# Two transformer layers with neighbourhood, differential and gated linear attention

A Trainium2 kernel in Tile, and a series of changes to it. Each change is traced through the code, then its result is given.

`run` loads the latent and context streams into the scoped pool `up`, forms the conditioning and first norm, then loops over two layers of `mixer`, `outproj` and `ffn`. Pool `cp` holds constants and the normed activations, split into float32r high and low parts. Pool `wp` streams weight blocks through two buffers, and `gemm` adds three products per block in PSUM. The PSUM tags `g`, `m` and `s` have two slots each and fill all eight banks; ScalarE and VectorE evacuate them, GpSimd takes some SBUF elementwise work, and `od` tiles in DRAM carry head outputs. The scoped pools `up`, `at` and `fp` follow one another in the same SBUF space, and recorded tile dependencies and slot releases order the engines and DMAs.

## The inputs

The reference program's inputs, by name, type and shape:

~~~text
x: float32 [1, 512, 1024]
c: float32 [1, 1024]
ctx: float32 [1, 256, 1024]
c_ctx: float32 [1024]
norm1: float32 [2, 1024]
norm2: float32 [2, 1024]
w_ada: float32 [2, 1024, 6144]
b_ada: float32 [2, 6144]
w_in: float32 [2, 1024, 3104]
qn_a: float32 [2, 64]
kn_a: float32 [2, 64]
rpb_a: float32 [2, 4, 15, 31]
qn_b: float32 [2, 32]
kn_b: float32 [2, 32]
lam_q1: float32 [2, 32]
lam_k1: float32 [2, 32]
lam_q2: float32 [2, 32]
lam_k2: float32 [2, 32]
subln_b: float32 [2, 64]
w_a2_f: float32 [2, 16, 256]
b_a_f: float32 [2, 256]
w_a2_b: float32 [2, 16, 256]
b_a_b: float32 [2, 256]
onorm_c: float32 [2, 128]
w_out: float32 [2, 1024, 1024]
w_g: float32 [2, 1024, 2816]
w_u: float32 [2, 1024, 2816]
conv_w: float32 [2, 3, 2816]
conv_b: float32 [2, 2816]
w_d: float32 [2, 2816, 1024]
~~~

## The kernel

This version passes the check below.

~~~python
import math
from contextlib import ExitStack
import numpy as np
import concourse.bass as bass
import concourse.tile as tile
from concourse import mybir
F32 = mybir.dt.float32
F32R = mybir.dt.float32r
I32 = mybir.dt.int32
U8 = mybir.dt.uint8
AF = mybir.ActivationFunctionType
ALU = mybir.AluOpType
AX = mybir.AxisListType
L = 2
D = 1024
TL = 512
TC = 256
TT = TL + TC
KT = D // 128
NFT = 22
PARTS = ((0, 8), (8, 7), (15, 7))
EPS = 1e-6
NEG = -1e30
GW = 64
LEVELS = (64, 32, 16, 8, 4, 2, 1)
C_N1, C_N2, C_BADA = 0, 8, 16
C_QA, C_KA, C_QB, C_KB, C_SUB, C_ON = 64, 65, 66, 67, 68, 69
C_BA = 70
C_CW, C_CB = 74, 140
C_LAM = 162
NVEC = C_LAM + 128
B_QA, B_KA, B_VA, B_QB, B_KB, B_VB = 0, 2, 4, 6, 8, 10
B_QC, B_KC, B_VC, B_GC = 12, 14, 16, 20
class Lay:
    pass
class Net:
    def __init__(self, tc, A, out, st, dbg=None):
        self.tc, self.A, self.out, self.dbg = tc, A, out, dbg
        nc = self.nc = tc.nc
        self.V, self.S, self.G, self.T = nc.vector, nc.scalar, nc.gpsimd, nc.tensor
        self.cp = st.enter_context(tc.tile_pool(name="cp", bufs=1))
        self.wp = st.enter_context(tc.tile_pool(name="wp", bufs=2))
        self.ps = st.enter_context(tc.tile_pool(name="ps", bufs=2, space=bass.MemoryType.PSUM))
        self.dp = st.enter_context(tc.tile_pool(name="dp", bufs=1, space=bass.MemoryType.DRAM))
    def run(self):
        tc, nc = self.tc, self.nc
        self.setup()
        lays = [self.layer_consts(0)]
        with tc.tile_pool(name="up", bufs=1) as up:
            self.silu_cond(up)
            xs = [up.tile([128, TL], F32, name=f"x{k}") for k in range(KT)]
            cs = [up.tile([128, TC], F32, name=f"c{k}") for k in range(KT)]
            sx, sc = [], []
            for k in range(KT):
                nc.sync.dma_start(out=xs[k], in_=self.A["xT"][k])
                nc.sync.dma_start(out=cs[k], in_=self.A["ctxT"][k])
            for ch in range(8, 16):
                self.ada_chunk(lays[0], ch, up, 4)
            for ch in range(0, 8):
                self.ada_chunk(lays[0], ch, up, 4)
            for k in range(KT):
                q = up.tile([128, TL], F32, name=f"sx{k}")
                self.S.activation(q, xs[k], AF.Square)
                sx.append(q)
                q = up.tile([128, TC], F32, name=f"sc{k}")
                self.S.activation(q, cs[k], AF.Square)
                sc.append(q)
            lays.append(self.layer_consts(1))
            self.late_consts()
            self.norm1(lays[0], up, xs, cs, sx, sc)
        self.dump("xn0", self.axh[3])
        hd = [self.A["xT"][k] for k in range(KT)]
        cd = [self.A["ctxT"][k] for k in range(KT)]
        for l in range(L):
            ly = lays[l]
            last = l == L - 1
            self.mixer(ly, not last, None if last else lays[l + 1])
            with tc.tile_pool(name=f"fp{l}", bufs=1, reuse_waits="tile") as fp:
                hs = [fp.tile([128, TL], F32, name=f"h{k}") for k in range(KT)]
                hc = [fp.tile([128, TC], F32, name=f"hc{k}") for k in range(KT)] if not last else None
                self.outproj(ly, fp, hs, hc, hd, cd)
                if last:
                    self.ffn(ly, fp, hs, hc, None)
                else:
                    nd = [self.dp.tile([128, TL], F32, name=f"hd{k}") for k in range(KT)]
                    accs = self.ffn(ly, fp, hs, hc, nd)
                    hd, cd = nd, None
                    self.norm1(lays[l + 1], fp, hs, hc, accs[0], accs[1])
    def dump(self, name, ap):
        if self.dbg is not None and name in self.dbg:
            self.nc.sync.dma_start(out=self.dbg[name], in_=ap.bitcast(F32) if ap.dtype == F32R else ap)
    def pg(self, n=512):
        return self.ps.tile([128, 512], F32, tag="g", name="pg")[:, :n]
    def pm(self, n=512):
        return self.ps.tile([128, 512], F32, tag="m", name="pm")[:, :n]
    def pz(self, n=1024):
        return self.ps.tile([128, 1024], F32, tag="s", name="pz")[:, :n]
    def const(self, name, shape, dt=F32, src=None):
        t = self.cp.tile(shape, dt, name="k_" + name)
        self.nc.sync.dma_start(out=t, in_=self.A[name] if src is None else src)
        return t
    def setup(self):
        cp = self.cp
        self.ident = self.const("ident", [128, 128])
        self.sel = self.const("sel", [128, 2])
        self.ind = {2: self.const("ind2", [128, 2]), 4: self.const("ind4", [128, 4])}
        self.ones = cp.tile([128, 1], F32, name="ones")
        self.V.memset(self.ones, 1.0)
        self.axh = [cp.tile([128, TL], F32R, name=f"axh{k}") for k in range(KT)]
        self.axl = [cp.tile([128, TL], F32R, name=f"axl{k}") for k in range(KT)]
        self.ach = [cp.tile([128, TC], F32R, name=f"ach{k}") for k in range(KT)]
        self.acl = [cp.tile([128, TC], F32R, name=f"acl{k}") for k in range(KT)]
        self.asb = cp.tile([128, TT], F32, name="asb")
        self.csil = cp.tile([128, KT, 32], F32, name="csil")
    def silu_cond(self, up):
        cc = up.tile([128, KT, 32], F32, name="cc")
        self.nc.sync.dma_start(out=cc, in_=self.A["cc"])
        th = up.tile([128, KT, 32], F32, name="cth")
        self.S.activation(th, cc, AF.Tanh, scale=0.5)
        self.V.scalar_tensor_tensor(out=self.csil, in0=th, scalar=1.0, in1=cc, op0=ALU.add, op1=ALU.mult)
    def late_consts(self):
        self.rot = self.const("rot", [128, 128])
        self.cosT = self.const("cosT", [128, TL])
        self.sinT = self.const("sinT", [128, TL])
        self.cmask = self.const("cmask", [128, TT])
        self.amask = self.const("amask", [128, 7, 128], U8)
    def layer_consts(self, l):
        V, S, cp = self.V, self.S, self.cp
        y = Lay()
        y.l = l
        lam_init = 0.8 - 0.6 * math.exp(-0.3 * l)
        vec = y.vec = self.const(f"vec{l}", [128, NVEC], src=self.A["vec"][l])
        y.ada = [cp.tile([128, KT, 2], F32, name=f"ada{l}_{p}") for p in range(6)]
        g = y.g = cp.tile([128, 4], F32, name=f"gq{l}")
        for i, (c, f) in enumerate(((C_QA, 64 ** -0.5), (C_QB, 32 ** -0.5), (C_SUB, 1.0 - lam_init), (C_ON, 0.5))):
            V.tensor_scalar(out=g[:, i:i + 1], in0=vec[:, c:c + 1], scalar1=f, scalar2=None, op0=ALU.mult)
        lam = cp.tile([128, 2, 32], F32, name=f"lamp{l}")
        lv = vec[:, C_LAM:C_LAM + 128].rearrange("p (a b d) -> p a b d", a=2, b=2)
        V.tensor_tensor(out=lam, in0=lv[:, :, 0, :], in1=lv[:, :, 1, :], op=ALU.mult)
        ls = cp.tile([128, 6], F32, name=f"lams{l}")
        V.tensor_reduce(out=ls[:, 0:2], in_=lam, op=ALU.add, axis=AX.X)
        S.activation(ls[:, 2:4], ls[:, 0:2], AF.Exp)
        V.tensor_tensor(out=ls[:, 4:5], in0=ls[:, 2:3], in1=ls[:, 3:4], op=ALU.subtract)
        V.tensor_scalar(out=ls[:, 5:6], in0=ls[:, 4:5], scalar1=lam_init, scalar2=None, op0=ALU.add)
        y.lam = ls[:, 5:6]
        y.cw = cp.tile([128, 88], F32, name=f"cw{l}")
        V.tensor_scalar(out=y.cw, in0=vec[:, C_CW:C_CW + 88], scalar1=0.5, scalar2=None, op0=ALU.mult)
        return y
    def newton(self, src, n, d):
        V, w = self.V, self.wp
        x = w.tile([128, 64], F32, tag="nx", name="nx")[:, :n]
        V.tensor_scalar(out=x, in0=src, scalar1=1.0 / d, scalar2=EPS, op0=ALU.mult, op1=ALU.add)
        ii = w.tile([128, 64], I32, tag="ni", name="ni")[:, :n]
        V.tensor_scalar(out=ii, in0=x.bitcast(I32), scalar1=1, scalar2=None, op0=ALU.arith_shift_right)
        y = w.tile([128, 64], F32, tag="ny", name="ny")[:, :n]
        V.tensor_scalar(out=y.bitcast(I32), in0=ii, scalar1=-1.0, scalar2=float(0x5F3759DF), op0=ALU.mult, op1=ALU.add)
        t = w.tile([128, 64], F32, tag="nt", name="nt")[:, :n]
        for _ in range(3):
            V.tensor_tensor(out=t, in0=y, in1=y, op=ALU.mult)
            V.scalar_tensor_tensor(out=t, in0=t, scalar=-0.5, in1=x, op0=ALU.mult, op1=ALU.mult)
            V.scalar_tensor_tensor(out=y, in0=t, scalar=1.5, in1=y, op0=ALU.add, op1=ALU.mult)
        return y
    def load_w(self, src, n=1024):
        with self.tc.high_priority(offset=3000):
            raw = self.wp.tile([128, 1024], F32, tag="wr", name="wr")[:, :n]
            self.nc.sync.dma_start(out=raw, in_=src)
            hi = self.wp.tile([128, 1024], F32R, tag="wh", name="wh")[:, :n]
            self.S.copy(hi, raw)
            lo = self.wp.tile([128, 1024], F32R, tag="wl", name="wl")[:, :n]
            self.V.tensor_tensor(out=lo, in0=raw, in1=hi.bitcast(F32), op=ALU.subtract)
        return hi.rearrange("p (k m) -> p k m", m=128), lo.rearrange("p (k m) -> p k m", m=128)
    def gemm(self, ps, w, ah, al):
        wh, wl = w
        n = len(ah)
        for k in range(n):
            self.T.matmul(ps, lhsT=wh[:, k, :], rhs=ah[k], start=(k == 0), stop=False)
            self.T.matmul(ps, lhsT=wh[:, k, :], rhs=al[k], start=False, stop=False)
            self.T.matmul(ps, lhsT=wl[:, k, :], rhs=ah[k], start=False, stop=(k == n - 1))
    def split(self, x, hi, lo, eng=None):
        self.S.copy(hi, x)
        (eng or self.V).tensor_tensor(out=lo, in0=x, in1=hi.bitcast(F32), op=ALU.subtract)
    def ada_chunk(self, y, ch, pool, bufs):
        T = self.T
        ps = self.pm(256)
        for half in range(2):
            raw = pool.tile([128, 4, 256], F32, tag="ar", name="ar", bufs=bufs)
            self.nc.sync.dma_start(out=raw, in_=self.A["w_ada"][y.l, ch, half])
            for j in range(4):
                T.matmul(ps[32 * j:32 * j + 32, :], lhsT=self.csil[:, half * 4 + j, :], rhs=raw[:, j, :],
                         start=(half == 0), stop=(half == 1))
        sb = self.wp.tile([128, 256], F32, tag="asb", name="adasb", bufs=1)
        self.S.copy(sb, ps)
        pt = self.pm(4)
        for m in range(2):
            T.matmul(pt[:, 2 * m:2 * m + 2], lhsT=sb[:, m * 128:(m + 1) * 128], rhs=self.sel, start=True, stop=True)
        part, k0 = ch // 4, (ch % 4) * 2
        b = y.vec[:, C_BADA + part * 8 + k0:C_BADA + part * 8 + k0 + 2]
        self.V.tensor_tensor(out=y.ada[part][:, k0:k0 + 2, :], in0=pt.rearrange("p (a b) -> p a b", b=2),
                             in1=b.unsqueeze(2).to_broadcast([128, 2, 2]), op=ALU.add)
    def norm_bcast(self, accs, T):
        n = T // 128
        st = self.pm(n)
        for t in range(n):
            for i, a in enumerate(accs):
                self.T.matmul(st[:, t:t + 1], lhsT=a[:, t * 128:(t + 1) * 128], rhs=self.ones,
                              start=(i == 0), stop=(i == len(accs) - 1))
        r = self.newton(st, n, D)
        bc = self.pm(T)
        for t in range(n):
            self.T.matmul(bc[:, t * 128:(t + 1) * 128], lhsT=r[:, t:t + 1].to_broadcast([128, 128]),
                          rhs=self.ident, start=True, stop=True)
        return bc
    def make_xn(self, y, pool, hs, accs, s, which, wab):
        V, S, G = self.V, self.S, self.G
        T = (TL, TC)[s]
        ah, al = ((self.axh, self.axl), (self.ach, self.acl))[s]
        coef, shift = y.coef[which], y.ada[3 * which]
        bc = self.norm_bcast(accs, T)
        gates = self.pm(T) if wab is not None else None
        xs = []
        for k in range(KT):
            t1 = pool.tile([128, TL], F32, tag="xt", name="xt", bufs=2)[:, :T]
            V.tensor_tensor(out=t1, in0=hs[k], in1=bc, op=ALU.mult)
            xn = pool.tile([128, TL], F32, tag="xm", name="xm", bufs=5)[:, :T]
            S.activation(xn, t1, AF.Identity, bias=shift[:, k, s:s + 1], scale=coef[:, k, s:s + 1])
            V.tensor_copy(ah[k], xn)
            G.tensor_tensor(out=al[k], in0=xn, in1=ah[k].bitcast(F32), op=ALU.subtract)
            if wab is not None:
                xs.append(xn)
                if k % 4 == 3:
                    for j in range(4):
                        self.T.matmul(gates[32 * j:32 * j + 32, :], lhsT=wab[:, k - 3 + j, :], rhs=xs[j],
                                      start=(k == 3), stop=(k == 7))
                    xs = []
        if wab is not None:
            S.copy(self.asb[:, s * TL:s * TL + T], gates)
    def coefs(self, y, which):
        a = self.cp.tile([128, KT, 2], F32, name=f"mc{y.l}_{which}")
        c0 = (C_N1, C_N2)[which]
        n = y.vec[:, c0:c0 + 8].unsqueeze(2).to_broadcast([128, KT, 2])
        self.V.scalar_tensor_tensor(out=a, in0=y.ada[3 * which + 1], scalar=1.0, in1=n, op0=ALU.add, op1=ALU.mult)
        y.coef[which] = a
    def norm1(self, y, pool, hs, hc, accl, accc):
        cp = self.cp
        y.coef = {}
        y.wab = cp.tile([128, KT, 32], F32, tag="wab", name="wab")
        self.nc.sync.dma_start(out=y.wab, in_=self.A["wab"][y.l])
        y.wa2 = cp.tile([128, 4, 128], F32, tag="wa2", name="wa2")
        self.nc.sync.dma_start(out=y.wa2, in_=self.A["wa2"][y.l])
        self.coefs(y, 0)
        self.make_xn(y, pool, hs, accl, 0, 0, y.wab)
        self.make_xn(y, pool, hc, accc, 1, 0, y.wab)
    def proj(self, y, block, lat=True, ctx=True):
        w = self.load_w(self.A["w_in"][y.l, block])
        a = b = None
        if lat:
            a = self.pg(TL)
            self.gemm(a, w, self.axh, self.axl)
        if ctx:
            b = self.pg(TC)
            self.gemm(b, w, self.ach, self.acl)
        return a, b
    def raw(self, at, ps, perm=False, scale=None):
        S = self.S
        x = at.tile([128, TT], F32, tag="x", name="x", bufs=3)
        a, b = ps
        o = x[:, 0:TL]
        if perm:
            a = a.rearrange("p (r w) -> p w r", w=GW)
            o = o.rearrange("p (w r) -> p w r", w=GW)
        if scale is None:
            S.copy(o, a)
            if b is not None:
                S.copy(x[:, TL:TT], b)
        else:
            S.activation(o, a, AF.Copy, scale=scale)
            if b is not None:
                S.activation(x[:, TL:TT], b, AF.Copy, scale=scale)
        return x
    def head_rms(self, at, xs, G, d):
        n = sum(T // 128 for _, T in xs)
        st = self.pm(n * G)
        i, offs = 0, []
        for x, T in xs:
            sq = at.tile([128, TT], F32, tag="sq", name="sq", bufs=1)[:, :T]
            self.S.activation(sq, x[:, :T], AF.Square)
            offs.append(i)
            rhs = self.ones if G == 1 else self.ind[G]
            for t in range(T // 128):
                self.T.matmul(st[:, i * G:(i + 1) * G], lhsT=sq[:, t * 128:(t + 1) * 128], rhs=rhs, start=True, stop=True)
                i += 1
        return self.newton(st, n * G, d), offs
    def head_bcast(self, r, off, G, T):
        m = 128 // G
        bc = self.pz(T)
        for t in range(T // 128):
            for g in range(G):
                c = (off + t) * G + g
                self.T.matmul(bc[m * g:m * (g + 1), t * 128:(t + 1) * 128], lhsT=r[:, c:c + 1].to_broadcast([128, m]),
                              rhs=self.ident, start=True, stop=True)
        return bc
    def scaled(self, at, x, gain, bc, T, tag="xn", bufs=2):
        o = at.tile([128, TT], F32, tag=tag, name=tag, bufs=bufs)
        self.V.scalar_tensor_tensor(out=o[:, :T], in0=x[:, :T], scalar=gain, in1=bc, op0=ALU.mult, op1=ALU.mult)
        return o
    def to_tokens(self, out, x, n):
        for a in range(0, n, 8):
            m = min(8, n - a)
            tp = self.pz(m * 128)
            for t in range(m):
                self.T.transpose(tp[:, t * 128:(t + 1) * 128], x[:, (a + t) * 128:(a + t + 1) * 128], self.ident)
            self.S.copy(out[:, a:a + m, :], tp.rearrange("p (t f) -> p t f", f=128))
    def diff_pair(self, y, at, pr, ctxq):
        nc, V, S, T = self.nc, self.V, self.S, self.T
        Tq = TT if ctxq else TL
        xq = self.raw(at, self.proj(y, B_QB + pr, ctx=ctxq))
        xk = self.raw(at, self.proj(y, B_KB + pr))
        r, offs = self.head_rms(at, [(xq, Tq), (xk, TT)], 4, 32)
        stacks = []
        for i, (x, Tn, gain) in enumerate(((xq, Tq, y.g[:, 1:2]), (xk, TT, y.vec[:, C_KB:C_KB + 1]))):
            xn = self.scaled(at, x, gain, self.head_bcast(r, offs[i], 4, Tn), Tn)
            rp = self.pz(TL)
            T.matmul(rp, lhsT=self.rot, rhs=xn[:, :TL], start=True, stop=True)
            t1 = at.tile([128, TL], F32, tag="t1", name="t1", bufs=2)
            self.G.tensor_tensor(out=t1, in0=xn[:, :TL], in1=self.cosT, op=ALU.mult)
            V.tensor_tensor(out=xn[:, :TL], in0=rp, in1=self.sinT, op=ALU.mult)
            V.tensor_tensor(out=xn[:, :TL], in0=xn[:, :TL], in1=t1, op=ALU.add)
            hi = at.tile([128, TT], F32R, tag="hi", name="hi", bufs=1)[:, :Tn]
            lo = at.tile([128, TT], F32R, tag="lo", name="lo", bufs=1)[:, :Tn]
            self.split(xn[:, :Tn], hi, lo)
            ss = []
            for c in range(4):
                s = at.tile([128, TT], F32R, tag="st", name="st", bufs=8)[:, :Tn]
                for j, src in enumerate(((hi, hi, lo, lo), (hi, lo, hi, lo))[i]):
                    nc.sync.dma_start(out=s[32 * j:32 * j + 32, :].bitcast(F32), in_=src[32 * c:32 * c + 32, :].bitcast(F32))
                ss.append(s)
            stacks.append(ss)
        qs, ks = stacks
        xv = self.raw(at, self.proj(y, B_VB + pr))
        vt = at.tile([128, 7, 128], F32, tag="vt", name="vt", bufs=1)
        self.to_tokens(vt, xv, 6)
        ob = at.tile([128, TT], F32, tag="ob", name="ob", bufs=1)
        for qt in range(Tq // 128):
            k0, k1 = (0, TT) if qt < 4 else (TL, TT)
            nk = k1 - k0
            wts = []
            for hh in range(2):
                P = at.tile([128, 2, TT], F32, tag="cmp", name="P", bufs=2)
                sm = at.tile([128, 8], F32, tag="sm", name="sm", bufs=4)
                for c in range(2):
                    s = self.pz(nk)
                    lhs = qs[2 * hh + c][:, qt * 128:(qt + 1) * 128]
                    for a in range(k0, k1, 512):
                        b = min(k1, a + 512)
                        T.matmul(s[:, a - k0:b - k0], lhsT=lhs, rhs=ks[2 * hh + c][:, a:b], start=True, stop=True)
                    V.tensor_reduce(out=sm[:, c:c + 1], in_=s, op=ALU.max, axis=AX.X, negate=True)
                    S.activation(P[:, c, :nk], s, AF.Exp, bias=sm[:, c:c + 1], accum_out=sm[:, 2 + c:3 + c])
                V.reciprocal(out=sm[:, 4:6], in_=sm[:, 2:4])
                V.tensor_tensor(out=sm[:, 6:7], in0=sm[:, 5:6], in1=y.lam, op=ALU.mult)
                V.tensor_scalar(out=P[:, 1, :nk], in0=P[:, 1, :nk], scalar1=sm[:, 6:7], scalar2=None, op0=ALU.mult)
                V.scalar_tensor_tensor(out=P[:, 0, :nk], in0=P[:, 0, :nk], scalar=sm[:, 4:5], in1=P[:, 1, :nk],
                                       op0=ALU.mult, op1=ALU.subtract)
                wt = at.tile([128, 6, 128], F32, tag="wt", name="wt", bufs=2)
                self.to_tokens(wt, P[:, 0, :], nk // 128)
                wts.append(wt)
            po = self.pm(128)
            n = nk // 128
            for t in range(n):
                for hh in range(2):
                    T.matmul(po[64 * hh:64 * hh + 64, :], lhsT=vt[:, k0 // 128 + t, 64 * hh:64 * hh + 64], rhs=wts[hh][:, t, :],
                             start=(t == 0), stop=(t == n - 1))
            S.copy(ob[:, qt * 128:(qt + 1) * 128], po)
        r, _ = self.head_rms(at, [(ob, Tq)], 2, 64)
        o = self.scaled(at, ob, y.g[:, 2:3], self.head_bcast(r, 0, 2, Tq), Tq)
        self.spill(y, 2 + pr, o, Tq)
    def spill(self, y, k, o, T, t0=0):
        if k not in y.od:
            y.od[k] = self.dp.tile([128, TT], F32, name=f"od{y.l}_{k}")
        self.nc.sync.dma_start(out=y.od[k][:, t0:t0 + T], in_=o[:, :T])
    def gla_pair(self, y, at, pr, ctxo):
        V, S, G, T = self.V, self.S, self.G, self.T
        qk = at.tile([128, 2, TT], F32, tag="qk", name="qk", bufs=1)
        a, b = self.proj(y, B_QC + pr, ctx=ctxo)
        S.activation(qk[:, 0, :TL], a, AF.Copy, scale=64 ** -0.5)
        if ctxo:
            S.activation(qk[:, 0, TL:], b, AF.Copy, scale=64 ** -0.5)
        a, b = self.proj(y, B_KC + pr)
        S.copy(qk[:, 1, :TL], a)
        S.copy(qk[:, 1, TL:], b)
        vg = []
        for hh in range(2):
            xv = self.raw(at, self.proj(y, B_VC + 2 * pr + hh))
            v = at.tile([128, 6, 128], F32, tag="vg", name="vg", bufs=2)
            self.to_tokens(v, xv, 6)
            vg.append(v)
        B = at.tile([128, 2, TT], F32, tag="B", name="B", bufs=1)
        lt = at.tile([128, 2, TT], F32, tag="cmp", name="lt", bufs=2)
        for d in range(2):
            z = self.pz(TT)
            w = y.wa2[:, 2 * d + pr, :]
            T.matmul(z[:, :TL], lhsT=w, rhs=self.asb[:, :TL], start=True, stop=True)
            T.matmul(z[:, TL:TT], lhsT=w, rhs=self.asb[:, TL:], start=True, stop=True)
            ba = y.vec[:, C_BA + 2 * d + pr:C_BA + 2 * d + pr + 1]
            S.activation(lt[:, d, :], z, AF.Abs, bias=ba)
            V.tensor_scalar(out=B[:, d, :], in0=z, scalar1=ba, scalar2=0.0, op0=ALU.add, op1=ALU.min)
        S.activation(lt, lt, AF.Exp, scale=-1.0)
        S.activation(lt, lt, AF.Ln, bias=self.ones)
        V.tensor_tensor(out=lt, in0=B, in1=lt, op=ALU.subtract)
        cm = self.cmask
        c3 = lambda ap: ap.rearrange("p (c t) -> p c t", t=128)
        V.tensor_tensor_scan(out=B[:, 0, :], data0=cm, data1=lt[:, 0, :], initial=0.0, op0=ALU.mult, op1=ALU.add)
        V.tensor_tensor_scan(out=B[:, 1, ::-1], data0=cm, data1=lt[:, 1, ::-1], initial=0.0, op0=ALU.mult, op1=ALU.add)
        Bc = B.rearrange("p d (c t) -> p d c t", t=128)
        dec = at.tile([128, 2, 6], F32, tag="dec", name="dec", bufs=2)
        S.activation(dec[:, 0, :], Bc[:, 0, :, 127], AF.Exp, scale=1.0 / 16)
        S.activation(dec[:, 1, :], Bc[:, 1, :, 0], AF.Exp, scale=1.0 / 16)
        states = [{}, {}]
        for d, order in ((0, (4, 5, 0, 1, 2, 3)), (1, (5, 4, 3, 2, 1, 0))):
            kh = at.tile([128, TT], F32, tag="xn", name="kh", bufs=2)
            ref = Bc[:, d, :, 127:128] if d == 0 else Bc[:, d, :, 0:1]
            V.tensor_tensor(out=c3(kh), in0=ref.to_broadcast([128, 6, 128]), in1=Bc[:, d], op=ALU.subtract)
            S.activation(kh, kh, AF.Exp, scale=1.0 / 16)
            V.tensor_tensor(out=kh, in0=kh, in1=qk[:, 1, :], op=ALU.mult)
            kt = at.tile([128, 6, 128], F32, tag="wt", name="kt", bufs=2)
            self.to_tokens(kt, kh, 6)
            prev = None
            for i in range(5):
                c = order[i]
                u = self.pm(128)
                for hh in range(2):
                    T.matmul(u[64 * hh:64 * hh + 64, :], lhsT=kt[:, c, 64 * hh:64 * hh + 64], rhs=vg[hh][:, c, :],
                             start=True, stop=True)
                s = at.tile([128, 128], F32, tag="state", name="state", bufs=10)
                if prev is None:
                    S.copy(s, u)
                else:
                    V.scalar_tensor_tensor(out=s, in0=prev, scalar=dec[:, d, c:c + 1], in1=u, op0=ALU.mult, op1=ALU.add)
                states[d][order[i + 1]] = prev = s
        To = TT if ctxo else TL
        for t0, nch in ((0, 4), (TL, 2))[:2 if ctxo else 1]:
            n = nch * 128
            am = at.tile([128, 1024], F32, tag="am", name="am", bufs=1)[:, :2 * n].rearrange("p (h t) -> p h t", h=2)
            for li in range(8):
                if li < 7:
                    lv = LEVELS[li]
                    e = at.tile([128, 2, TT], F32, tag="cmp", name="lv", bufs=2)[:, :, :n]
                    half = lambda ap: ap.rearrange("p (j two n) -> p j two n", two=2, n=lv)
                    bf, bb = half(B[:, 0, t0:t0 + n]), half(B[:, 1, t0:t0 + n])
                    eq, ek = half(e[:, 0, :]), half(e[:, 1, :])
                    shp = [128, n // (2 * lv), lv]
                    rf = bf[:, :, 0, lv - 1:lv].to_broadcast(shp)
                    rb = bb[:, :, 1, 0:1].to_broadcast(shp)
                    eng = G if li in (1, 3) else V
                    eng.tensor_tensor(out=eq[:, :, 1, :], in0=bf[:, :, 1, :], in1=rf, op=ALU.subtract)
                    eng.tensor_tensor(out=eq[:, :, 0, :], in0=bb[:, :, 0, :], in1=rb, op=ALU.subtract)
                    if lv > 1:
                        eng.tensor_tensor(out=ek[:, :, 0, :], in0=rf, in1=bf[:, :, 0, :], op=ALU.subtract)
                        eng.tensor_tensor(out=ek[:, :, 1, :], in0=rb, in1=bb[:, :, 1, :], op=ALU.subtract)
                        S.activation(e, e, AF.Exp, scale=1.0 / 16)
                        V.tensor_tensor(out=e, in0=e, in1=qk[:, :, t0:t0 + n], op=ALU.mult)
                        kc = e[:, 1, :]
                    else:
                        S.activation(e[:, 0, :], e[:, 0, :], AF.Exp, scale=1.0 / 16)
                        V.tensor_tensor(out=e[:, 0, :], in0=e[:, 0, :], in1=qk[:, 0, t0:t0 + n], op=ALU.mult)
                        kc = qk[:, 1, t0:t0 + n]
                    qc = e[:, 0, :]
                else:
                    q2 = at.tile([128, TT], F32, tag="sq", name="q2", bufs=1)[:, :n]
                    S.activation(q2, qk[:, 0, t0:t0 + n], AF.Copy, scale=2.0)
                    qc, kc = q2, qk[:, 1, t0:t0 + n]
                s = self.pz().rearrange("p (h t) -> p h t", h=2)[:, :, :n]
                for c in range(nch):
                    for hh in range(2):
                        T.matmul(s[:, hh, c * 128:(c + 1) * 128], lhsT=kc[64 * hh:64 * hh + 64, c * 128:(c + 1) * 128],
                                 rhs=qc[64 * hh:64 * hh + 64, c * 128:(c + 1) * 128], start=True, stop=True)
                if li == 0:
                    S.copy(am, s)
                else:
                    c4 = lambda ap: ap.rearrange("p h (c t) -> p h c t", t=128)
                    m = self.amask[:, li - 1, :].unsqueeze(1).unsqueeze(1).to_broadcast([128, 2, nch, 128])
                    V.copy_predicated(c4(am), m, c4(s))
            qh = []
            for d in range(2):
                q = at.tile([128, TL], F32, tag="xn", name="qh", bufs=2)[:, :n]
                S.activation(q, B[:, d, t0:t0 + n], AF.Exp, scale=1.0 / 16)
                V.tensor_tensor(out=q, in0=q, in1=qk[:, 0, t0:t0 + n], op=ALU.mult)
                qh.append(q)
            oxs = []
            for hh in range(2):
                po = self.pm(n)
                for c in range(nch):
                    cg = t0 // 128 + c
                    o = po[:, c * 128:(c + 1) * 128]
                    terms = [(vg[hh][:, cg, :], am[:, hh, c * 128:(c + 1) * 128])]
                    for d in range(2):
                        if cg in states[d]:
                            terms.append((states[d][cg][64 * hh:64 * hh + 64, :], qh[d][64 * hh:64 * hh + 64, c * 128:(c + 1) * 128]))
                    for i, (lh, rh) in enumerate(terms):
                        T.matmul(o, lhsT=lh, rhs=rh, start=(i == 0), stop=(i == len(terms) - 1))
                ox = at.tile([128, TL], F32, tag="og", name="og", bufs=2)[:, :n]
                S.copy(ox, po)
                oxs.append(ox)
            r, offs = self.head_rms(at, [(o, n) for o in oxs], 1, 128)
            for hh in range(2):
                o = self.scaled(at, oxs[hh], y.g[:, 3:4], self.head_bcast(r, offs[hh], 1, n), n)
                self.spill(y, 4 + 2 * pr + hh, o, n, t0)
    def na_pair(self, y, at, pr, ctxq):
        nc, V, S, T = self.nc, self.V, self.S, self.T
        Tq = TT if ctxq else TL
        xq = self.raw(at, self.proj(y, B_QA + pr, ctx=ctxq), perm=True)
        xk = self.raw(at, self.proj(y, B_KA + pr), perm=True)
        r, offs = self.head_rms(at, [(xq, Tq), (xk, TT)], 2, 64)
        parts = []
        for i, (x, Tn, gain) in enumerate(((xq, Tq, y.g[:, 0:1]), (xk, TT, y.vec[:, C_KA:C_KA + 1]))):
            xn = self.scaled(at, x, gain, self.head_bcast(r, offs[i], 2, Tn), Tn)
            hi = at.tile([128, TT], F32R, tag="st", name="st", bufs=8)[:, :Tn]
            lo = at.tile([128, TT], F32R, tag="st", name="st", bufs=8)[:, :Tn]
            self.split(xn[:, :Tn], hi, lo)
            parts.append((hi, lo))
        (qh, ql), (kh, kl) = parts
        a, b = self.proj(y, B_VA + pr)
        xv = at.tile([128, 2, TT], F32, tag="cmp", name="xv", bufs=2).rearrange("p a b -> p (a b)")
        self.G.memset(xv[:, 0:64], 0.0)
        self.G.memset(xv[:, 576:640], 0.0)
        S.copy(xv[:, 64:576].rearrange("p (w r) -> p w r", w=GW), a.rearrange("p (r w) -> p w r", w=GW))
        S.copy(xv[:, 640:896], b)
        vt = at.tile([128, 7, 128], F32, tag="vt", name="vt", bufs=1)
        self.to_tokens(vt, xv, 7)
        ob = at.tile([128, TT], F32, tag="st", name="on", bufs=8)
        y.na[pr] = ob
        for qt in range(Tq // 128):
            lat = qt < 4
            bias = None
            if lat:
                bias = at.tile([128, 2, 256], F32, tag="t1", name="bias", bufs=2)
                nc.sync.dma_start(out=bias, in_=self.A["bias"][y.l, pr, (0, 1, 1, 2)[qt]])
            if not lat:
                wb, segs, lo_, hi_ = None, ((0, 256, TL),), 0, 256
                tiles = ((0, 5), (128, 6))
            elif qt == 0:
                wb, segs, lo_, hi_ = (64, 256), ((64, 192, 0), (256, 256, TL)), 64, 512
            elif qt == 3:
                wb, segs, lo_, hi_ = (256, 448), ((0, 256, TL), (256, 192, 320)), 0, 448
            else:
                wb, segs, lo_, hi_ = (0, 256), ((0, 256, 128 * qt - 64), (256, 256, TL)), 0, 512
            if lat:
                w0, c0 = (256, 0) if qt == 3 else (0, 256)
                tiles = ((w0, qt), (w0 + 128, qt + 1), (c0, 5), (c0 + 128, 6))
            P = at.tile([128, 2, TT], F32, tag="cmp", name="P", bufs=2)
            n = len(tiles)
            wts = []
            for hh in range(2):
                sm = at.tile([128, 8], F32, tag="sm", name="sm", bufs=4)
                rows = slice(64 * hh, 64 * hh + 64)
                s = self.pz(512)
                for c, cnt, key in segs:
                    o = s[:, c:c + cnt]
                    qc = slice(qt * 128, qt * 128 + 128)
                    kc = slice(key, key + cnt)
                    T.matmul(o, lhsT=qh[rows, qc], rhs=kh[rows, kc], start=True, stop=False)
                    T.matmul(o, lhsT=qh[rows, qc], rhs=kl[rows, kc], start=False, stop=False)
                    T.matmul(o, lhsT=ql[rows, qc], rhs=kh[rows, kc], start=False, stop=True)
                if lat:
                    u0 = 64 if qt == 0 else 0
                    V.tensor_tensor(out=s[:, wb[0]:wb[1]], in0=s[:, wb[0]:wb[1]], in1=bias[:, hh, u0:u0 + wb[1] - wb[0]], op=ALU.add)
                V.tensor_reduce(out=sm[:, 0:1], in_=s[:, lo_:hi_], op=ALU.max, axis=AX.X, negate=True)
                if lat and qt == 0:
                    self.G.memset(P[:, hh, 0:64], 0.0)
                if lat and qt == 3:
                    self.G.memset(P[:, hh, 448:512], 0.0)
                S.activation(P[:, hh, lo_:hi_], s[:, lo_:hi_], AF.Exp, bias=sm[:, 0:1], accum_out=sm[:, 1:2])
                V.reciprocal(out=sm[:, 2:3], in_=sm[:, 1:2])
                V.tensor_scalar(out=P[:, hh, lo_:hi_], in0=P[:, hh, lo_:hi_], scalar1=sm[:, 2:3], scalar2=None, op0=ALU.mult)
                wt = at.tile([128, 6, 128], F32, tag="wt", name="wt", bufs=2)
                self.to_tokens(wt, P[:, hh, :], n)
                wts.append(wt)
            po = self.pm(128)
            for i, (c, v) in enumerate(tiles):
                for hh in range(2):
                    T.matmul(po[64 * hh:64 * hh + 64, :], lhsT=vt[:, v, 64 * hh:64 * hh + 64], rhs=wts[hh][:, c // 128, :],
                             start=(i == 0), stop=(i == n - 1))
            if lat:
                S.copy(ob[:, :TL].rearrange("p (r w) -> p w r", w=GW)[:, 16 * qt:16 * qt + 16, :],
                       po.rearrange("p (w r) -> p w r", r=8))
            else:
                S.copy(ob[:, qt * 128:(qt + 1) * 128], po)
    def mixer(self, y, ctxo, nxt):
        tc, V, S = self.tc, self.V, self.S
        y.od, y.gl, y.na = {}, {}, {}
        To = TT if ctxo else TL
        with tc.tile_pool(name=f"at{y.l}", bufs=1, reuse_waits="tile") as at:
            for pr in range(2):
                self.diff_pair(y, at, pr, ctxo)
                self.gla_pair(y, at, pr, ctxo)
            for pr in range(2):
                self.na_pair(y, at, pr, ctxo)
            gl = []
            for hd in range(4):
                a, b = self.proj(y, B_GC + hd, ctx=ctxo)
                o = at.tile([128, TT], F32, tag="st", name="og", bufs=8)
                self.nc.sync.dma_start(out=o[:, :To], in_=y.od[4 + hd][:, :To])
                sg = at.tile([128, TT], F32, tag="x", name="sg", bufs=3)
                for p, t0, n in ((a, 0, TL), (b, TL, TC))[:2 if ctxo else 1]:
                    S.activation(sg[:, t0:t0 + n], p, AF.Tanh, scale=0.5)
                    V.scalar_tensor_tensor(out=sg[:, t0:t0 + n], in0=sg[:, t0:t0 + n], scalar=1.0, in1=p, op0=ALU.add, op1=ALU.mult)
                V.tensor_tensor(out=o[:, :To], in0=o[:, :To], in1=sg[:, :To], op=ALU.mult)
                gl.append(o)
            for ch in range(8, 24):
                self.ada_chunk(y, ch, self.wp, 1)
            if nxt is not None:
                for ch in range(0, 8):
                    self.ada_chunk(nxt, ch, self.wp, 1)
            self.coefs(y, 1)
            for k in (2, 3, 4, 5, 6, 7, 0, 1):
                if k < 2:
                    o = y.na[k]
                elif k < 4:
                    o = at.tile([128, TT], F32, tag="x", name="or", bufs=3)
                    self.nc.sync.dma_start(out=o[:, :To], in_=y.od[k][:, :To])
                else:
                    o = gl[k - 4]
                self.dump(f"o{y.l}_{k}", o[:, :To])
                self.split(o[:, :TL], self.axh[k], self.axl[k])
                if ctxo:
                    self.split(o[:, TL:], self.ach[k], self.acl[k])
    def resid(self, y, fp, part, o, ps, hs, s, T, accs):
        V, S, G = self.V, self.S, self.G
        V.scalar_tensor_tensor(out=hs[o], in0=ps, scalar=y.ada[part][:, o, s:s + 1], in1=hs[o], op0=ALU.mult, op1=ALU.add)
        if accs is None:
            return
        if o == 0 or o == KT - 1:
            q = fp.tile([128, T], F32, tag=f"acc{s}", name="acc", bufs=2)
            S.activation(q, hs[o], AF.Square)
            accs.append(q)
        else:
            q = fp.tile([128, T], F32, tag=f"sq{s}", name="sqr", bufs=1)
            S.activation(q, hs[o], AF.Square)
            G.tensor_tensor(out=accs[0], in0=accs[0], in1=q, op=ALU.add)
    def outproj(self, y, fp, hs, hc, hd, cd):
        accl, accc = [], []
        for o in range(KT):
            self.nc.sync.dma_start(out=hs[o], in_=hd[o])
            if hc is not None:
                self.nc.sync.dma_start(out=hc[o], in_=cd[o])
            w = self.load_w(self.A["w_out"][y.l, o])
            ps = self.pg(TL)
            self.gemm(ps, w, self.axh, self.axl)
            self.resid(y, fp, 2, o, ps, hs, 0, TL, accl)
            if hc is not None:
                ps = self.pg(TC)
                self.gemm(ps, w, self.ach, self.acl)
                self.resid(y, fp, 2, o, ps, hc, 1, TC, accc)
        self.make_xn(y, fp, hs, accl, 0, 1, None)
        if hc is not None:
            self.make_xn(y, fp, hc, accc, 1, 1, None)
    def conv_gate(self, y, fp, f, a, u, s, T, hi, lo):
        V, S = self.V, self.S
        cw = y.cw
        c = fp.tile([128, T], F32, tag=f"cv{s}", name="cv", bufs=2)
        S.activation(c, a, AF.Identity, bias=cw[:, 66 + f:67 + f], scale=cw[:, 3 * f + 1:3 * f + 2])
        V.scalar_tensor_tensor(out=c[:, 1:], in0=a[:, :T - 1], scalar=cw[:, 3 * f:3 * f + 1], in1=c[:, 1:], op0=ALU.mult, op1=ALU.add)
        V.scalar_tensor_tensor(out=c[:, :T - 1], in0=a[:, 1:], scalar=cw[:, 3 * f + 2:3 * f + 3], in1=c[:, :T - 1],
                               op0=ALU.mult, op1=ALU.add)
        th = fp.tile([128, T], F32, tag=f"th{s}", name="th", bufs=2)
        S.activation(th, c, AF.Tanh)
        V.scalar_tensor_tensor(out=th, in0=th, scalar=1.0, in1=c, op0=ALU.add, op1=ALU.mult)
        V.tensor_tensor(out=th, in0=th, in1=u, op=ALU.mult)
        self.split(th, hi, lo)
    def ffn(self, y, fp, hs, hc, nd):
        l = y.l
        gh = [fp.tile([128, TL], F32R, name=f"gh{i}") for i in range(8)]
        gl = [fp.tile([128, TL], F32R, name=f"gl{i}") for i in range(8)]
        if hc is not None:
            ch = [fp.tile([128, TC], F32R, name=f"ch{i}") for i in range(8)]
            cl = [fp.tile([128, TC], F32R, name=f"cl{i}") for i in range(8)]
        accl, accc = [], []
        for pi, (p0, n) in enumerate(PARTS):
            for i in range(n):
                f = p0 + i
                ps = self.pz(1024)
                pc = self.pm(512)
                for j, wn in enumerate(("w_g", "w_u")):
                    w = self.load_w(self.A[wn][l, f])
                    self.gemm(ps[:, j * TL:(j + 1) * TL], w, self.axh, self.axl)
                    if hc is not None:
                        self.gemm(pc[:, j * TC:(j + 1) * TC], w, self.ach, self.acl)
                self.conv_gate(y, fp, f, ps[:, :TL], ps[:, TL:], 0, TL, gh[i], gl[i])
                if hc is not None:
                    self.conv_gate(y, fp, f, pc[:, :TC], pc[:, TC:], 1, TC, ch[i], cl[i])
            end = pi == len(PARTS) - 1
            for o in range(KT):
                w = self.load_w(self.A["w_d"][l, pi, o][:, :n * 128], n * 128)
                ps = self.pg(TL)
                self.gemm(ps, w, gh[:n], gl[:n])
                self.resid(y, fp, 5, o, ps, hs, 0, TL, accl if end and nd is not None else None)
                if end:
                    self.nc.sync.dma_start(out=self.out[o] if nd is None else nd[o], in_=hs[o])
                if hc is not None:
                    ps = self.pg(TC)
                    self.gemm(ps, w, ch[:n], cl[:n])
                    self.resid(y, fp, 5, o, ps, hc, 1, TC, accc if end else None)
        return accl, accc
def body(tc, A, out, dbg=None):
    with ExitStack() as st:
        Net(tc, A, out, st, dbg).run()
def pack(x, c, ctx, c_ctx, norm1, norm2, w_ada, b_ada, w_in, qn_a, kn_a, rpb_a, qn_b, kn_b, lam_q1, lam_k1, lam_q2, lam_k2,
         subln_b, w_a2_f, b_a_f, w_a2_b, b_a_b, onorm_c, w_out, w_g, w_u, conv_w, conv_b, w_d):
    f4 = np.float32
    A = {}
    A["xT"] = x[0].T.reshape(KT, 128, TL)
    A["ctxT"] = ctx[0].T.reshape(KT, 128, TC)
    cc = np.zeros((128, KT, 32), f4)
    cc[:, :, 0] = c[0].reshape(KT, 128).T
    cc[:, :, 1] = c_ctx.reshape(KT, 128).T
    A["cc"] = cc
    A["w_ada"] = w_ada.reshape(L, 2, 4, 128, 24, 256).transpose(0, 4, 1, 3, 2, 5)
    def blocks(w, kts):
        n = w.shape[-1] // 128
        return w.reshape(L, kts, 128, n, 128).transpose(0, 3, 2, 1, 4).reshape(L, n, 128, kts * 128)
    A["w_in"] = blocks(w_in[:, :, :3072], KT)
    A["wab"] = w_in[:, :, 3072:].reshape(L, KT, 128, 32).transpose(0, 2, 1, 3)
    A["w_out"] = blocks(w_out, KT)
    A["w_g"] = blocks(w_g, KT)
    A["w_u"] = blocks(w_u, KT)
    wd = np.zeros((L, len(PARTS), KT, 128, 1024), f4)
    for i, (p0, n) in enumerate(PARTS):
        b = w_d[:, p0 * 128:(p0 + n) * 128].reshape(L, n, 128, KT, 128).transpose(0, 3, 2, 1, 4)
        wd[:, i, :, :, :n * 128] = b.reshape(L, KT, 128, n * 128)
    A["w_d"] = wd
    wa2 = np.zeros((L, 4, 32, 4, 128), f4)
    wa2[:, :, 0:16, 0:2] = w_a2_f.reshape(L, 1, 16, 2, 128)
    wa2[:, :, 16:32, 2:4] = w_a2_b.reshape(L, 1, 16, 2, 128)
    A["wa2"] = wa2.reshape(L, 128, 4, 128)
    v = np.zeros((L, 128, NVEC), f4)
    cols = lambda a: a.reshape(L, -1, 128).transpose(0, 2, 1)
    v[:, :, C_N1:C_N1 + 8] = cols(norm1)
    v[:, :, C_N2:C_N2 + 8] = cols(norm2)
    v[:, :, C_BADA:C_BADA + 48] = cols(b_ada)
    for col, g in ((C_QA, qn_a), (C_KA, kn_a), (C_QB, qn_b), (C_KB, kn_b), (C_SUB, subln_b), (C_ON, onorm_c)):
        v[:, :, col] = np.tile(g, (1, 128 // g.shape[-1]))
    v[:, :, C_BA:C_BA + 2] = cols(b_a_f)
    v[:, :, C_BA + 2:C_BA + 4] = cols(b_a_b)
    v[:, :, C_CW:C_CW + 66] = conv_w.reshape(L, 3, NFT, 128).transpose(0, 3, 2, 1).reshape(L, 128, 66)
    v[:, :, C_CB:C_CB + 22] = cols(conv_b)
    v[:, :, C_LAM:] = np.concatenate([lam_q1, lam_k1, lam_q2, lam_k2], -1)[:, None, :]
    A["vec"] = v
    p = np.arange(128)
    j = np.arange(256)
    bias = np.zeros((L, 2, 3, 128, 2, 256), f4)
    for ty, qt in enumerate((0, 1, 3)):
        qw, qr = 16 * qt + p // 8, p % 8
        kw, kr = 16 * qt - 8 + j // 8, j % 8
        c0 = np.clip(qw - 8, 0, GW - 16)
        ok = (kw[None] >= c0[:, None]) & (kw[None] < c0[:, None] + 16)
        ro = kr[None] - qr[:, None] + 7
        co = np.clip(kw[None] - qw[:, None], -15, 15) + 15
        for pr in range(2):
            for hh in range(2):
                bias[:, pr, ty, :, hh, :] = np.where(ok[None], rpb_a[:, 2 * pr + hh][:, ro, co], f4(NEG))
    A["bias"] = bias
    A["ident"] = np.eye(128, dtype=f4)
    sel = np.zeros((128, 2), f4)
    sel[0::32, 0] = 0.5
    sel[1::32, 1] = 0.5
    A["sel"] = sel
    for g in (2, 4):
        A[f"ind{g}"] = (p[:, None] // (128 // g) == np.arange(g)[None]).astype(f4)
    d = p % 32
    inv = (f4(10000.0) ** (-np.arange(8, dtype=f4) / f4(8))).astype(f4)
    t = np.arange(TL)
    pos = np.where((d < 16)[:, None], (t // GW)[None], (t % GW)[None]).astype(f4)
    ang = pos * inv[d % 8][:, None]
    A["cosT"] = np.cos(ang).astype(f4)
    A["sinT"] = np.sin(ang).astype(f4)
    rot = np.zeros((128, 128), f4)
    for i in range(128):
        if i % 16 < 8:
            rot[i + 8, i] = -1.0
        else:
            rot[i - 8, i] = 1.0
    A["rot"] = rot
    cm = np.ones((128, TT), f4)
    cm[:, ::128] = 0.0
    A["cmask"] = cm
    am = np.zeros((128, 7, 128), np.uint8)
    for i, lv in enumerate(LEVELS[1:]):
        same = (p[:, None] // (2 * lv)) == (p[None] // (2 * lv))
        other = (p[:, None] // lv) != (p[None] // lv)
        am[:, i] = same & other
    am[:, 6] = np.eye(128)
    A["amask"] = am
    return {k: np.ascontiguousarray(a) for k, a in A.items()}
def kernel(**inputs):
    import concourse.bacc as bacc
    from concourse.bass_utils import run_bass_kernel_spmd
    arrays = pack(**{k: np.asarray(v) for k, v in inputs.items()})
    nc = bacc.Bacc("TRN2", target_bir_lowering=False, num_devices=1)
    A = {k: nc.dram_tensor(f"in_{k}_dram", a.shape, mybir.dt.from_np(a.dtype), kind="ExternalInput").ap() for k, a in arrays.items()}
    out = nc.dram_tensor("out_0_dram", (KT, 128, TL), F32, kind="ExternalOutput").ap()
    with tile.TileContext(nc) as tc:
        body(tc, A, out)
    r = run_bass_kernel_spmd(nc, [{f"in_{k}_dram": a for k, a in arrays.items()}], core_ids=[0])
    got = r.results[0]["out_0_dram"]
    return np.ascontiguousarray(got.reshape(D, TL).T)[None]
~~~

## The check

Each version is built for the chip and then run in the instruction-level simulator with its race detector on. The run must end, and the outputs must be finite and agree with the reference within bounds. A version can fail by a data race (a PSUM bank conflict among them), a semaphore race, a deadlock, NaN or inf, wrong values, a read of memory that it has not written, or a refusal by the build. The simulator fills memory that was never written with NaN and refuses most reads of bytes that still belong to an earlier tile. Tile gives a tile its slot at its first write; tiles of one tag take their slots in the order in which the code first writes them, while other ready work may be reordered; a deadlock over slots is found when the kernel is built.

## Change 1, to the kernel above

This one passes the check and is taken as given; some later changes start from it.

~~~diff
--- before.py
+++ after.py
@@ -66,7 +66,7 @@
                 self.S.activation(q, cs[k], AF.Square)
                 sc.append(q)
             lays.append(self.layer_consts(1))
-            self.late_consts()
+            self.late_consts(up)
             self.norm1(lays[0], up, xs, cs, sx, sc)
         self.dump("xn0", self.axh[3])
         hd = [self.A["xT"][k] for k in range(KT)]
@@ -118,7 +118,7 @@
         th = up.tile([128, KT, 32], F32, name="cth")
         self.S.activation(th, cc, AF.Tanh, scale=0.5)
         self.V.scalar_tensor_tensor(out=self.csil, in0=th, scalar=1.0, in1=cc, op0=ALU.add, op1=ALU.mult)
-    def late_consts(self):
+    def late_consts(self, up):
         self.rot = self.const("rot", [128, 128])
         self.cosT = self.const("cosT", [128, TL])
         self.sinT = self.const("sinT", [128, TL])
~~~

## Change 2, to the kernel above

~~~diff
--- before.py
+++ after.py
@@ -439,7 +439,7 @@
         To = TT if ctxo else TL
         for t0, nch in ((0, 4), (TL, 2))[:2 if ctxo else 1]:
             n = nch * 128
-            am = at.tile([128, 1024], F32, tag="am", name="am", bufs=1)[:, :2 * n].rearrange("p (h t) -> p h t", h=2)
+            am = at.tile([128, 1024], F32, tag="am", name="am", bufs=1)[:, :2 * n]
             for li in range(8):
                 if li < 7:
                     lv = LEVELS[li]
@@ -468,17 +468,16 @@
                     q2 = at.tile([128, TT], F32, tag="sq", name="q2", bufs=1)[:, :n]
                     S.activation(q2, qk[:, 0, t0:t0 + n], AF.Copy, scale=2.0)
                     qc, kc = q2, qk[:, 1, t0:t0 + n]
-                s = self.pz().rearrange("p (h t) -> p h t", h=2)[:, :, :n]
+                s = self.pz(2 * n)
                 for c in range(nch):
                     for hh in range(2):
-                        T.matmul(s[:, hh, c * 128:(c + 1) * 128], lhsT=kc[64 * hh:64 * hh + 64, c * 128:(c + 1) * 128],
+                        j = 2 * c + hh
+                        T.matmul(s[:, j * 128:(j + 1) * 128], lhsT=kc[64 * hh:64 * hh + 64, c * 128:(c + 1) * 128],
                                  rhs=qc[64 * hh:64 * hh + 64, c * 128:(c + 1) * 128], start=True, stop=True)
                 if li == 0:
                     S.copy(am, s)
                 else:
-                    c4 = lambda ap: ap.rearrange("p h (c t) -> p h c t", t=128)
-                    m = self.amask[:, li - 1, :].unsqueeze(1).unsqueeze(1).to_broadcast([128, 2, nch, 128])
-                    V.copy_predicated(c4(am), m, c4(s))
+                    V.copy_predicated(c3(am), self.amask[:, li - 1, :].unsqueeze(1).to_broadcast([128, 2 * nch, 128]), c3(s))
             qh = []
             for d in range(2):
                 q = at.tile([128, TL], F32, tag="xn", name="qh", bufs=2)[:, :n]
@@ -491,7 +490,7 @@
                 for c in range(nch):
                     cg = t0 // 128 + c
                     o = po[:, c * 128:(c + 1) * 128]
-                    terms = [(vg[hh][:, cg, :], am[:, hh, c * 128:(c + 1) * 128])]
+                    terms = [(vg[hh][:, cg, :], am[:, (2 * c + hh) * 128:(2 * c + hh + 1) * 128])]
                     for d in range(2):
                         if cg in states[d]:
                             terms.append((states[d][cg][64 * hh:64 * hh + 64, :], qh[d][64 * hh:64 * hh + 64, c * 128:(c + 1) * 128]))
@@ -629,11 +628,11 @@
         if accs is None:
             return
         if o == 0 or o == KT - 1:
-            q = fp.tile([128, T], F32, tag=f"acc{s}", name="acc", bufs=2)
+            q = fp.tile([128, T], F32, tag=f"acc{s}", name="acc", bufs=3)
             S.activation(q, hs[o], AF.Square)
             accs.append(q)
         else:
-            q = fp.tile([128, T], F32, tag=f"sq{s}", name="sqr", bufs=1)
+            q = fp.tile([128, T], F32, tag=f"sq{s}", name="sqr", bufs=2)
             S.activation(q, hs[o], AF.Square)
             G.tensor_tensor(out=accs[0], in0=accs[0], in1=q, op=ALU.add)
     def outproj(self, y, fp, hs, hc, hd, cd):
~~~

The change orders the blocks of `s` and `am` in `gla_pair` by chunk, then head, and gives tags `acc{s}` and `sq{s}` one more buffer each. Two things are to be checked: whether `hh = 0` and `hh = 1` matmuls, reading different row halves, may write one PSUM bank of `s` in succession, and whether layer 0's `fp` pool fits in SBUF beside `cp` and `wp`.

A PSUM bank holds 512 fp32 columns. Block `j = 2 * c + hh` puts blocks 0 to 3 in the first bank, so consecutive matmuls there read rows 0-63, then 64-127, and both write all 128 partitions. The Trainium skill's PSUM page says that different row tiles may not access one bank at the same time and that software must keep them apart; its TensorE page has such matmuls run concurrently. By those pages the layout is a fault on the chip, one that would show when the matmuls execute.

Pools are placed while the kernel is built. `cp` takes 68.6 KiB per partition and `wp` 31, and of about 208 KiB usable some 108.4 are left.

Layer 0's `fp` holds `hs` and `hc` 24 KiB, `gh`, `gl`, `ch` and `cl` 48, `xt` and `xm` 14, `cv` and `th` 12: 98 in all. Three `acc0` and `acc1` slots add 6 + 3, and two `sq0` and `sq1` slots add 4 + 2. The sum is 113 KiB, so `fp0` has no room and no matmul is ever run.

Verdict: the build refuses it.

Result: the version was refused by the build.

~~~text
ValueError: Not enough space for pool "fp0" with 113 kb per partition, max_allocated=0 in MemoryType.SB. There was 108.21875 kb per partition left
  Pool allocated at kernel.py:78
  line 800, in kernel: body(tc, A, out)
  line 703, in body: with ExitStack() as st:
~~~

## Change 3, on top of change 1

~~~diff
--- before.py
+++ after.py
@@ -123,7 +123,10 @@
         self.cosT = self.const("cosT", [128, TL])
         self.sinT = self.const("sinT", [128, TL])
         self.cmask = self.const("cmask", [128, TT])
-        self.amask = self.const("amask", [128, 7, 128], U8)
+        am = up.tile([128, 7, 128], F32, name="am")
+        self.nc.sync.dma_start(out=am, in_=self.A["amask"])
+        self.amask = self.cp.tile([128, 7, 128], U8, name="amask")
+        self.V.tensor_copy(self.amask, am)
     def layer_consts(self, l):
         V, S, cp = self.V, self.S, self.cp
         y = Lay()
@@ -633,7 +636,7 @@
             S.activation(q, hs[o], AF.Square)
             accs.append(q)
         else:
-            q = fp.tile([128, T], F32, tag=f"sq{s}", name="sqr", bufs=1)
+            q = fp.tile([128, T], F32, tag=f"sq{s}", name="sqr", bufs=2)
             S.activation(q, hs[o], AF.Square)
             G.tensor_tensor(out=accs[0], in0=accs[0], in1=q, op=ALU.add)
     def outproj(self, y, fp, hs, hc, hd, cd):
~~~

The change loads `amask` into a float32 tile `am` of `up`, copies it to a uint8 tile of `cp`, and gives tag `sq{s}` in `resid` two buffers. Two things are to be checked: whether the array that `pack` stores as `A["amask"]` has a dtype that `nc.sync.dma_start` may move into `am`, and whether layer 0's `fp` pool fits in SBUF beside `cp` and `wp`.

`pack` still builds the mask with `am = np.zeros((128, 7, 128), np.uint8)`, and storing `same & other` and `np.eye(128)` into it does not alter that dtype. `kernel` declares each input's DRAM tensor with `mybir.dt.from_np(a.dtype)`, so `self.A["amask"]` is uint8. The new tile is `up.tile([128, 7, 128], F32, name="am")`. The line `self.nc.sync.dma_start(out=am, in_=self.A["amask"])` therefore asks for a move from uint8 to float32.

The Trainium skill's DMA page ties a cast during a DMA to the GpSimd queue, since software writes those descriptors, and says that this is enforced at build time. The sync queue generates descriptors in hardware, so this line is not legal.

The second place is a fault too. `fp0` needs 98 KiB besides `acc` and `sq`, then 6 for `acc0` and `acc1` and 6 for the doubled `sq0` and `sq1`: 110 KiB, against about 108.4 left by `cp` and `wp`. But `late_consts` is traced inside `up`, ahead of any `fp` tile, so the illegal DMA is met first.

Verdict: the build refuses it.

Result: the version was refused by the build.

~~~text
ValueError: only gpsimd can initiate dmas that cast (dtypes that differ, or float32r to float32r), but attempted to cast in_=AP(tensor=DRamTensorHandle(name='in_amask_dram', shape=VecI64([128, 7, 128]), dtype=dt.uint8, base_partition=0, manual_sbuf_range=None, manual_base_name=None, donated_from=None), offset=0, ap=[[896, 128], [128, 7], [1, 128]], const_val=None, runtime_checks=(), dep_tracking_offset=None) to out=AP(tensor=Tile(name='am_538', shape=VecI64([128, 7, 128]), dtype=dt.float32, base_partition=0, manual_sbuf_range=None, manual_base_name=None, donated_from=None), offset=0, ap=[[896, 128], [128, 7], [1, 128]], const_val=None, runtime_checks=(), dep_tracking_offset=None)
  line 804, in kernel: body(tc, A, out)
  line 708, in body: Net(tc, A, out, st, dbg).run()
  line 69, in run: self.late_consts(up)
[cut]
~~~

## Change 4, on top of change 1

~~~diff
--- before.py
+++ after.py
@@ -123,7 +123,10 @@
         self.cosT = self.const("cosT", [128, TL])
         self.sinT = self.const("sinT", [128, TL])
         self.cmask = self.const("cmask", [128, TT])
-        self.amask = self.const("amask", [128, 7, 128], U8)
+        am = up.tile([128, 7, 128], F32, name="am")
+        self.nc.sync.dma_start(out=am, in_=self.A["amask"])
+        self.amask = self.cp.tile([128, 7, 128], U8, name="amask")
+        self.V.tensor_copy(self.amask, am)
     def layer_consts(self, l):
         V, S, cp = self.V, self.S, self.cp
         y = Lay()
@@ -782,7 +785,7 @@
     cm = np.ones((128, TT), f4)
     cm[:, ::128] = 0.0
     A["cmask"] = cm
-    am = np.zeros((128, 7, 128), np.uint8)
+    am = np.zeros((128, 7, 128), f4)
     for i, lv in enumerate(LEVELS[1:]):
         same = (p[:, None] // (2 * lv)) == (p[None] // (2 * lv))
         other = (p[:, None] // lv) != (p[None] // lv)
~~~

The change packs `amask` as float32, loads it into a tile `am` of the pool `up`, and copies it with VectorE to a uint8 tile of `cp`. Two things are to be checked: whether the copy leaves in `self.amask` the zeros and ones that `copy_predicated` reads in this kernel, and whether `up` has room for `am` and keeps its bytes until `V.tensor_copy` has read them.

`am` in `pack` is float32, and `same & other` and `np.eye(128)` store only 0.0 and 1.0. `kernel` takes the DRAM dtype from the array, so the sync DMA moves float32 into a float32 tile with no cast. `self.V.tensor_copy(self.amask, am)` converts to uint8; VectorE computes in fp32, in which 0 and 1 are exact. `copy_predicated` then reads the same 0 and 1 bytes, from a `cp` tile that stays open to the end of the kernel.

`am` needs 3.5 KiB per partition. The rest of `up` is `x` and `c` 24 KiB, `sx` and `sc` 24, `ar` 16, `xt` and `xm` 14, `cc` and `cth` 2. With `am` that is 83.5, and with `cp` at 68.6 and `wp` at 31 the sum is 183.1 KiB, under about 208.

`am` is the only tile of its tag in `up`. The copy depends on the DMA's completion, and the tile's release depends on both accessors, so later pools take these bytes after the copy has read them.

Verdict: it passes the check.

Result: the version passed the check.
